# A change to a kernel

A Trainium2 kernel in raw Bass. Each change is traced through the code before it is run; then its result is given, and at the end why.

## The inputs

From the reference program:

~~~python
D_MODEL = 1024
BATCH = 1
SEQ = 256
DEPTH = 2
CTX_LEN = 256
GRID_W = 64
HG_HEADS = 4
HG_DK = 128
HG_DV = 128
HG_WIDTH = HG_HEADS * HG_DK
POOL_WINDOWS = (2, 4, 8, 16)
POOL_GROUPS = len(POOL_WINDOWS)
POOL_WIDTH = 512
POOL_GD = POOL_WIDTH // POOL_GROUPS
D_FF = 2816
CHUNK = 64
N_MOD = 9
EPS = 1e-6
IN_SIZES = (HG_WIDTH, HG_WIDTH, HG_WIDTH, HG_HEADS * HG_DV, HG_HEADS * HG_DV, POOL_WIDTH, D_MODEL, D_MODEL)
IN_COLS = sum(IN_SIZES)
IN_SPLITS = tuple(int(s) for s in np.cumsum(IN_SIZES)[:-1])
kernel_name = 'hgrn2_pool_macaron_hybrid'
_drawn_inputs = setup_inputs
def setup_inputs(seed: int = 0) -> dict:
    key = jax.random.key(seed)
    ks = jax.random.split(key, 19)
    nrm = lambda k, shape, s: jax.random.normal(k, shape, jnp.float32) * s
    return {
        'x': nrm(ks[0], (BATCH, SEQ, D_MODEL), 1.0),
        'c': nrm(ks[1], (BATCH, D_MODEL), 1.0),
        'ctx': nrm(ks[2], (BATCH, CTX_LEN, D_MODEL), 1.0),
        'c_ctx': nrm(ks[3], (D_MODEL,), 1.0),
        'ada_w': nrm(ks[4], (DEPTH, D_MODEL, N_MOD * D_MODEL), D_MODEL ** -0.5),
        'ada_b': nrm(ks[5], (DEPTH, N_MOD * D_MODEL), 0.02),
        'norm_w': 1.0 + nrm(ks[6], (DEPTH, 3, D_MODEL), 0.02),
        'ffn_wg': nrm(ks[7], (DEPTH, 2, D_MODEL, D_FF), D_MODEL ** -0.5),
        'ffn_wu': nrm(ks[8], (DEPTH, 2, D_MODEL, D_FF), D_MODEL ** -0.5),
        'ffn_wd': nrm(ks[9], (DEPTH, 2, D_FF, D_MODEL), D_FF ** -0.5),
        'w_in': nrm(ks[10], (DEPTH, D_MODEL, IN_COLS), D_MODEL ** -0.5),
        'lower_bounds': nrm(ks[11], (2, DEPTH, HG_WIDTH), 0.5),
        'hg_norm_w': 1.0 + nrm(ks[12], (DEPTH, HG_HEADS * HG_DV), 0.02),
        'pool_w': nrm(ks[13], (DEPTH, POOL_GROUPS, POOL_GD, POOL_GD), POOL_GD ** -0.5),
        'pool_scale': 1.0 + nrm(ks[14], (DEPTH, POOL_WIDTH), 0.02),
        'w_branch_a': nrm(ks[15], (DEPTH, HG_HEADS * HG_DV, D_MODEL), (HG_HEADS * HG_DV) ** -0.5),
        'w_branch_b': nrm(ks[16], (DEPTH, POOL_WIDTH, D_MODEL), POOL_WIDTH ** -0.5),
        'w_out': nrm(ks[17], (DEPTH, D_MODEL, D_MODEL), D_MODEL ** -0.5),
        'final_norm_w': 1.0 + nrm(ks[18], (D_MODEL,), 0.02),
    }
def setup_inputs(seed=0):
    import zlib
    import numpy as np
    out = dict(_drawn_inputs(seed))
    spreads = {}
    factors = {'ctx': 5.795,
     'c_ctx': 4.887,
     'norm_w': 2.801,
     'lower_bounds': 8.0,
     'hg_norm_w': 8.0,
     'pool_scale': 6.244,
     'final_norm_w': 2.903}
    for name, (base, spread) in spreads.items():
        noise = np.random.default_rng([zlib.crc32(name.encode()), seed]).standard_normal(out[name].shape)
        drawn = base * np.exp(spread * noise) if base else spread * noise
        out[name] = __import__('jax').numpy.asarray(drawn.astype(out[name].dtype))
    for name, factor in factors.items():
        out[name] = (out[name] * factor).astype(out[name].dtype)
    return out
~~~

## The kernel

This version passes the check below. Parts that the changes do not touch are left out, as marked.

~~~python
from contextlib import ExitStack
import numpy as np
import concourse.bass as bass
import concourse.mybir as mybir
from concourse.alu_op_type import AluOpType as ALU
ACT = mybir.ActivationFunctionType
F32 = mybir.dt.float32
F32R = mybir.dt.float32r
BF16 = mybir.dt.bfloat16
U8 = mybir.dt.uint8
P = 128
D = 1024
ND = D // P
TOK = 256
ALL = 2 * TOK
NLAYER = 2
NMOD = 9
NF = 2816 // P
PARTS = (8, 8, 6)
NH = 4
NG = 4
WINDOWS = (2, 4, 8, 16)
GRID_W = 64
EPS = 1e-6
UNIT = 1024
RING = 4
AHEAD = 3
START = 2 * ND
NLEVEL = 7
STEP_CROSS, STEP_STATE = NLEVEL + 1, NLEVEL + 2
NSTEP = NLEVEL + 3
FFN_UNITS = 2 * NF + len(PARTS) * ND
MIX_UNITS = 4 + 4 + 3 * 6 + 6 + 2 * ND + ND
LAYER_UNITS = 2 * FFN_UNITS + MIX_UNITS
N_UNITS = START + NLAYER * LAYER_UNITS
FFN_ADA = NF + 2 * ND
N_ADA = NLAYER * NMOD * ND - START
C_NORM = 0
C_ADAB = C_NORM + NLAYER * 3 * ND
C_HGW = C_ADAB + NLAYER * NMOD * ND
C_PSC = C_HGW + NLAYER * NH
C_LB = C_PSC + NLAYER * NG
C_FIN = C_LB + 2 * NLAYER * NH
N_COLS = C_FIN + ND
def ffn_base(layer, which):
    return START + layer * LAYER_UNITS + which * (FFN_UNITS + MIX_UNITS)
def mix_base(layer):
    return START + layer * LAYER_UNITS + FFN_UNITS
def ada_plan():
    plan, at = {}, 0
    for key, n in (((0, "ffn0"), FFN_ADA), ((0, "mix"), ND + 4), ((0, "ffn1"), FFN_ADA),
                   ((1, "ffn0"), FFN_ADA), ((1, "mix"), 2)):
        plan[key] = (at, n)
        at += n
    assert at == N_ADA
    return plan
ADA = ada_plan()
def program(nc, resid_in, c_in, c_cols_in, cols_in, poolw_in, box_in, masks_in, ident_in, weights, adaw, out):
    with ExitStack() as stack:
        sem = lambda name: stack.enter_context(nc.semaphore(name))
        at = [16640]
        def sb(name, shape, dt=F32, where=None):
            size = int(np.prod(shape[1:])) * mybir.dt.size(dt)
            offset = at[0] if where is None else where
            if where is None:
                at[0] += (size + 31) // 32 * 32
            return nc.alloc_sbuf_tensor_at(name, list(shape), dt, offset=offset), offset
        raw, raw_at = sb("raw", [P, RING, UNIT])
        w_lo, _ = sb("w_lo", [P, RING, ND, P], F32R, raw_at)
        w_hi, _ = sb("w_hi", [P, RING, ND, P], F32R)
        ada_raw, _ = sb("ada_raw", [P, 2, D])
        silu_c, _ = sb("silu_c", [P, 2, D])
        junk, _ = sb("junk", [P, 2, D], BF16)
        u_hi, u_hi_at = sb("u_hi", [P, ND, ALL], F32R)
        u_lo, _ = sb("u_lo", [P, ND, ALL], F32R)
        h, _ = sb("h", [P, ND, ALL])
        hid_hi, hid_hi_at = sb("hid_hi", [P, 8, ALL], F32R)
        hid_lo, hid_lo_at = sb("hid_lo", [P, 8, ALL], F32R)
        a_hi, a_lo = hid_hi[:, 0:4, :], hid_lo[:, 0:4, :]
        p_hi, p_lo = hid_hi[:, 4:8, :], hid_lo[:, 4:8, :]
        box = [sb(f"box{s}", [P, 2, NG, TOK], F32, at_)[0]
               for s, at_ in enumerate((hid_hi_at + 8192, hid_lo_at + 8192))]
        S, T, A, AX, scan_at = [], [], [], [], []
        for par in range(2):
            t, where = sb(f"S{par}", [P, 4, ALL])
            scan_at.append(where)
            S.append(t)
            T.append(sb(f"T{par}", [P, 2, ALL])[0])
            A.append(sb(f"A{par}", [P, 2, 2 * TOK])[0])
            AX.append(sb(f"AX{par}", [P, 2, TOK])[0])
        v, v_at = sb("v", [P, 4, NH * P])
        masks_f, _ = sb("masks_f", [P, NLEVEL, P], F32, v_at)
        gs, _ = sb("gs", [P, 2, ALL])
        sig_a, sig_a_at = sb("sig_a", [P, ND, ALL])
        m_hi, _ = sb("m_hi", [P, ND, ALL], F32R, scan_at[0])
        m_lo, _ = sb("m_lo", [P, ND, ALL], F32R, sig_a_at)
        silu_t, _ = sb("silu_t", [P, 2, ALL], F32, scan_at[0])
        hid_t, _ = sb("hid_t", [P, 2, ALL], F32, scan_at[0] + 4096)
        pv, _ = sb("pv", [P, 4, NG * P], F32, scan_at[0])
        dpool, _ = sb("dpool", [P, NG, ALL], F32, scan_at[0] + 8192)
        sq, _ = sb("sq", [P, 2, ALL], F32, scan_at[1])
        sq_sum, _ = sb("sq_sum", [P, ALL], F32, scan_at[1] + 4096)
        diag, _ = sb("diag", [P, ALL // P, P], F32, scan_at[1] + 6144)
        norm_t, _ = sb("norm_t", [P, 4, ALL], F32, scan_at[1] + 8192)
        sig_b, _ = sb("sig_b", [P, 2, ALL], F32, scan_at[1])
        mix_t, _ = sb("mix_t", [P, 2, 2, ALL], F32, scan_at[1] + 4096)
        start_w = [sb(f"start_w{n}", [P, START // 2, UNIT], F32, at_)[0] for n, at_ in enumerate((u_hi_at, hid_hi_at))]
        start_rows, _ = sb("start_rows", [P, 4, 512], F32, scan_at[1] + 8192)
        head_t, _ = sb("head_t", [P, 2, ALL])
        r_cols, _ = sb("r_cols", [P, 2, ALL // P])
        c_cols, _ = sb("c_cols", [P, ND, 2])
        cols, _ = sb("cols", [P, N_COLS])
        mod, _ = sb("mod", [P, 2, NLAYER * NMOD * ND])
        scale_c, _ = sb("scale_c", [P, 2, ND])
        shift_c, _ = sb("shift_c", [P, 2, ND])
        gate_c, _ = sb("gate_c", [P, 2, ND])
        lb_e, _ = sb("lb_e", [P, 4, NLAYER * 2 * NH])
        lb, _ = sb("lb", [P, 2, NLAYER, NH])
        one_lb, _ = sb("one_lb", [P, 2, NLAYER, NH])
        masks, _ = sb("masks", [P, NLEVEL, P], U8)
        ident, _ = sb("ident", [P, P])
        ones, _ = sb("ones", [P, P])
        eps_c, _ = sb("eps_c", [P, 1])
        sqrt_junk, _ = sb("sqrt_junk", [P, 1])
        poolw, _ = sb("poolw", [P, NG, P])
        assert at[0] <= 229344, at[0]
        bank = [stack.enter_context(nc.psum_tensor(f"bank{i}", [P, 512], F32)) for i in range(8)]
# ... lines 128 to 131 left out
        s_used = sem("units_multiplied")
# ... lines 133 to 156 left out
        s_uhi = sem("u_hi_ready")
        s_ulo = sem("u_lo_ready")
        s_chain = sem("vector_chain")
        s_proj = sem("projection_out")
        s_vout = sem("v_out")
        s_sga = sem("sig_a_out")
        s_prep = sem("operands_ready")
        s_score = sem("scored")
        s_merge = sem("merged")
        s_cross = sem("cross_copied")
        s_av = sem("head_out")
        s_hsq = sem("head_squared")
        s_x1 = sem("head_weighted")
        s_hss = sem("head_total")
# ... lines 171 to 180 left out
        s_pmm = sem("pool_products")
        s_phi = sem("p_hi_ready")
        s_plo = sem("p_lo_ready")
        s_sgb = sem("sig_b_out")
        s_mt = sem("merge_a")
        s_mg = sem("branches_merged")
        s_fin = sem("out_rows")
        s_out = sem("out_stored")
        def view(t, offset, *dims):
            whole = t[:]
            return bass.AP(whole.tensor, offset, [[whole.ap[0][0], P]] + [list(x) for x in dims])
        def streams(ntok):
            return range(ntok // TOK)
        def span(s):
            return slice(s * TOK, (s + 1) * TOK)
        block = stack.enter_context(nc.Block())
        @block.sync
        def _(sp):
            sp.dma_start(c_cols[:], c_cols_in).then_inc(s_ccland, 16)
            for k in range(ND):
                sp.dma_start(start_w[k // 4][:, 2 * (k % 4):2 * (k % 4) + 2, :],
                             weights[2 * k:2 * k + 2].rearrange("a p n -> p a n")).then_inc(s_start[k], 16)
                if k == ND // 2:
                    sp.dma_start(h[:], resid_in).then_inc(s_hland, 16)
            for u in range(RING):
                sp.dma_start(raw[:, u, :], weights[START + u]).then_inc(s_raw[u], 16)
            with sp.Fori(START // RING + 1, N_UNITS // RING) as i:
                for j in range(RING):
                    sp.wait_ge(s_used, i * RING + (j - RING + 1))
                    sp.dma_start(raw[:, j, :], weights[bass.ds(i * RING + j, 1)].rearrange("a p n -> (a p) n")
                                 ).then_inc(s_raw[j], 16)
            for d in range(ND):
                sp.wait_ge(s_fin, d + 1)
                sp.dma_start(out[:, d, :], sig_a[:, d, 0:TOK]).then_inc(s_out, 16)
            sp.wait_ge(s_out, 16 * ND)
        @block.gpsimd
        def _(pool):
            pool.memset(ones[:], 1.0).then_inc(s_const, 1)
            pool.memset(eps_c[:], EPS).then_inc(s_const, 1)
            pool.wait_ge(s_diag, 1)
            pool.dma_start(silu_c[:], c_in.partition_broadcast(P)).then_inc(s_cland, 16)
            for n in range(2):
                pool.dma_start(ada_raw[:, n, :], adaw[n]).then_inc(s_aland[n], 16)
            pool.dma_start(masks_f[:], masks_in).then_inc(s_mland, 16)
            def load(first, count):
                with pool.Fori(first // 2, (first + count) // 2) as i:
                    for j in range(2):
                        pool.wait_ge(s_ada, i * 4 + 2 * j)
                        pool.dma_start(ada_raw[:, j, :], adaw[bass.ds(i * 2 + j, 1)].rearrange("a p n -> (a p) n")
                                       ).then_inc(s_aland[j], 16)
            def mixer_tables(layer):
                pool.wait_ge(s_used, mix_base(layer))
                if layer:
                    pool.wait_ge(s_pmm, NG * layer)
                for s in range(2):
                    pool.dma_start(box[s][:], box_in[s]).then_inc(s_box, 16)
                pool.dma_start(poolw[:], poolw_in[layer]).then_inc(s_box, 16)
            load(2, ADA[(0, "mix")][0] - 2)
            mixer_tables(0)
            load(ADA[(0, "mix")][0], ADA[(1, "mix")][0] - ADA[(0, "mix")][0])
            mixer_tables(1)
            load(*ADA[(1, "mix")])
        @block.tensor
        def _(pe):
            def half(ps, slot, k0, k1, hi, lo, unit_wait, chunk_wait=None, done=False, start=None, stop=None):
                if unit_wait is not None:
                    pe.wait_ge(s_lo, unit_wait - START)
                for k in range(k0, k1):
                    if chunk_wait is not None:
                        pe.wait_ge(chunk_wait[0], chunk_wait[1] + k + 1)
                    first = k == k0 if start is None else start and k == k0
                    last = k == k1 - 1 if stop is None else stop and k == k1 - 1
                    pe.matmul(ps, w_hi[:, slot, k, :], hi(k), start=first, stop=False)
                    pe.matmul(ps, w_hi[:, slot, k, :], lo(k), start=False, stop=False)
                    mm = pe.matmul(ps, w_lo[:, slot, k, :], hi(k), start=False, stop=last)
                if done:
                    mm.then_inc(s_used, 1)
            def totals(ps, squares, nt):
                for t in range(nt // P):
                    mm = pe.matmul(ps[:, t:t + 1], squares[:, t * P:(t + 1) * P], ones[:, 0:1],
                                   start=True, stop=True)
                return mm
            def start_columns():
                pe.wait_ge(s_load, 32)
                for b in range(START):
                    if b % 4 == 0:
                        pe.wait_ge(s_rows, b // 4 + 1)
                    mm = pe.matmul(bank[6][:, 2 * b:2 * b + 2], start_rows[0:2, b // 4, b % 4 * P:(b % 4 + 1) * P],
                                   ident[0:2, 0:2], start=True, stop=True)
                mm.then_inc(s_cols, 1)
            def norm_total(n):
                nt = norm_tok(n)
                pe.wait_ge(s_sqs, (ND + 1) * (n + 1))
                totals(bank[4], sq_sum, nt).then_inc(s_ssq, 1)
                if n == 0:
                    start_columns()
                pe.wait_ge(s_diag, n + 1)
                pe.matmul(bank[5][:, 0:nt], ones[:], view(diag, 0, [1, nt]), start=True, stop=True).then_inc(s_bc, 1)
# ... lines 279 to 297 left out
                def up(i, b):
                    pe.wait_ge(s_up_free, i * 2 + (hid + b + 1))
                    for j in (2 * b, 2 * b + 1):
                        half(bank[j][:, 0:ntok], j, 0, ND, hi, lo, i * 4 + (base + j + 1), done=True)
# ... lines 302 to 318 left out
                    res += ND
            def scan_step(layer, head, step):
                n = layer * NH + head
                Sh = S[head % 2]
                ps = bank[6 if step == STEP_STATE else 4 + step % 2]
                pe.wait_ge(s_prep, NSTEP * n + step + 1)
                tiles = range(2 * (ffn_tok(layer, 1) // TOK))
                if step == STEP_STATE:
                    for a in range(2):
                        k0 = TOK + a * P
                        pe.matmul(ps[:, a * TOK:(a + 1) * TOK], Sh[:, 0, k0:k0 + P], Sh[:, 2, 0:TOK],
                                  start=True, stop=False)
                        mm = pe.matmul(ps[:, a * TOK:(a + 1) * TOK], Sh[:, 3, k0:k0 + P], Sh[:, 1, 0:TOK],
# ... lines 332 to 338 left out
                else:
                    for t in tiles:
                        if step == 0:
                            mm = pe.matmul(ps[:, t * P:(t + 1) * P], Sh[:, 2, t * P:(t + 1) * P],
                                           Sh[:, 1, t * P:(t + 1) * P], start=True, stop=True)
                            continue
                        hb = 1 << (step - 1)
                        for key, query, side in ((0, 2, hb), (3, 1, 0)):
                            cut = [2 * hb, P // (2 * hb)], [1, hb]
                            mm = pe.matmul(view(ps, t * P + side, *cut), Sh[:, key, t * P:(t + 1) * P],
                                           view(Sh, query * ALL + t * P + side, *cut), start=True, stop=True)
                mm.then_inc(s_score, 1)
            def head_out(layer, head):
                n = layer * NH + head
                par = head % 2
                vh = lambda tile: v[:, tile, head * P:(head + 1) * P]
                pe.wait_ge(s_merge, (NLEVEL + 1) * (n + 1))
                pe.wait_ge(s_cross, 2 * (n + 1))
                pe.wait_ge(s_proj, 6 * (n + 1))
                o = bank[7]
                for a in range(2):
                    pe.matmul(o[:, 0:TOK], vh(a), A[par][:, 0, a * TOK:(a + 1) * TOK], start=(a == 0), stop=False)
                for a in range(2):
                    mm = pe.matmul(o[:, 0:TOK], vh(2 + a), AX[par][:, a, :], start=False, stop=(a == 1))
                if ffn_tok(layer, 1) == ALL:
                    for a in range(2):
                        mm = pe.matmul(o[:, TOK:ALL], vh(2 + a), A[par][:, 1, a * TOK:(a + 1) * TOK],
                                       start=(a == 0), stop=(a == 1))
                mm.then_inc(s_av, 1)
            def head_total(layer, head):
                n = layer * NH + head
                pe.wait_ge(s_hsq, n + 1)
                totals(bank[6], head_t[:, 0, :], ffn_tok(layer, 1)).then_inc(s_hss, 1)
            def head_spread(layer, head):
                n = layer * NH + head
                nt = ffn_tok(layer, 1)
                pe.wait_ge(s_hdg, n + 1)
                pe.matmul(bank[6][:, 0:nt], ones[:], head_t[:, 0, 0:nt], start=True, stop=True).then_inc(s_hbc, 1)
            def natural(ps0, unit, j, ntile, half_of=(0, 2), u_wait=None):
                slot = unit % RING
# ... lines 379 to 502 left out
        def _(act):
            tables = [0]
            def split_next(base, i, j):
                act.wait_ge(s_used, i * 4 + (base + j - RING + 1) if i is not None else base + j - RING + 1)
                landed = (base + j - START) // RING + 1
                act.wait_ge(s_raw[j % RING], ((i + landed) if i is not None else landed) * 16)
                act.activation(view(w_hi, (j % RING) * UNIT, [1, UNIT]), raw[:, j % RING, :], ACT.Copy
                               ).then_inc(s_hi, 1)
            def square(n, i, d, res):
                nt = norm_tok(n)
                at4 = (lambda x: i * 4 + x) if i is not None else (lambda x: x)
                act.wait_ge(s_res, at4(4 + res + d + 1))
                if n or d:
                    act.wait_ge(s_sqs, at4((ND + 1) * n + d))
                src = h[:, bass.ds(at4(d), 1), 0:nt].rearrange("p a n -> p (a n)")
                act.activation(sq[:, d % 2, 0:nt], src, ACT.Square).then_inc(s_sq, 1)
            def load_sqrt():
                tables[0] += 1
                act.activation(sqrt_junk[:], eps_c[:], ACT.Sqrt).then_inc(s_table, 1)
                act.wait_ge(s_table, tables[0])
# ... lines 523 to 538 left out
            def ffn(layer, which, n_norm):
# ... lines 540 to 548 left out
                for part, n in enumerate(PARTS):
                    with act.Fori(0, n // 2) as i:
                        for b in range(2):
# ... lines 552 to 556 left out
                            act.activation(hid_hi[:, bass.ds(i * 2 + b, 1), 0:nt].rearrange("p a n -> p (a n)"),
                                           hid_t[:, b, 0:nt], ACT.Copy).then_inc(s_hid_hi, 1)
                    base += 2 * n
                    hid += n
# ... lines 561 to 576 left out
                    base += ND
            def proj(layer, head, which, ps, nt):
                par = head % 2
                if which == 0:
                    if layer * NH + head >= 2:
                        act.wait_ge(s_x1, layer * NH + head - 1)
                    act.activation(S[par][:, 1, 0:nt], ps[:, 0:nt], ACT.Silu).then_inc(s_proj, 1)
                elif which == 3:
                    act.activation(gs[:, par, 0:nt], ps[:, 0:nt], ACT.Silu).then_inc(s_proj, 1)
                else:
                    act.activation(T[par][:, which - 1, :], ps[:], ACT.Sigmoid).then_inc(s_proj, 1)
                    act.activation(S[par][:, 0 if which == 1 else 3, :], ps[:], ACT.Sigmoid, scale=-1.0
                                   ).then_inc(s_proj, 1)
            def head_std(n, nt):
                act.wait_ge(s_hss, n + 1)
                act.activation(r_cols[:, 1, 0:nt // P], bank[6][:, 0:nt // P], ACT.Sqrt, bias=eps_c[:],
                               scale=1.0 / P).then_inc(s_hstd, 1)
            def head_hi(layer, head, nt):
                act.wait_ge(s_at, layer * NH + head + 1)
                act.activation(a_hi[:, head, 0:nt], head_t[:, 1, 0:nt], ACT.Copy).then_inc(s_ahi, 1)
            def mixer(layer, n_norm):
                nt = ffn_tok(layer, 1)
                base = mix_base(layer)
                norm(n_norm)
                for j in range(4):
                    if j == 3:
                        split_next(base, None, j + AHEAD)
                        act.wait_ge(s_used, base + 4)
                        for t in range(4):
                            ins = act.activation(v[:, t, :], bank[t][:], ACT.Copy)
                        ins.then_inc(s_vout, 1)
                    else:
                        split_next(base, None, j + AHEAD)
                base += 4
                for j in range(4):
                    split_next(base, None, j + AHEAD)
                    act.wait_ge(s_used, base + j + 1)
                    proj(layer, 0, j, bank[4 + j], nt if j in (0, 3) else ALL)
                base += 4
                for head in range(NH):
                    n = layer * NH + head
                    par = head % 2
                    for piece in range(12):
                        j = piece // 2
                        if piece % 2:
                            split_next(base + j - (base + j) % 4, None, (base + j) % 4 + AHEAD)
                            act.wait_ge(s_used, base + j + 1)
                            if head < NH - 1:
                                if j < 4:
                                    proj(layer, head + 1, j, bank[j], nt if j in (0, 3) else ALL)
                                else:
                                    act.activation(sig_a[:, 2 * head + j - 4, 0:nt], bank[j - 4][:, 0:nt],
                                                   ACT.Sigmoid).then_inc(s_sga, 1)
                            elif j < 2:
                                act.activation(sig_a[:, 2 * head + j, 0:nt], bank[j][:, 0:nt], ACT.Sigmoid
# ... lines 632 to 634 left out
                        if piece == STEP_CROSS:
                            act.wait_ge(s_score, NSTEP * n + STEP_CROSS + 1)
                            for s in streams(nt):
                                ins = act.activation(A[par][:, s, P:3 * P], bank[4][:, span(s)], ACT.Copy)
                            ins.then_inc(s_cross, 1)
                        elif piece == STEP_STATE:
                            act.wait_ge(s_score, NSTEP * n + STEP_STATE + 1)
                            act.activation(AX[par][:], bank[6][:].rearrange("p (a t) -> p a t", a=2), ACT.Copy
                                           ).then_inc(s_cross, 1)
# ... lines 644 to 651 left out
                for t in range(nt // P):
                    ins = act.activation(pv[:, t, :], bank[t][:], ACT.Copy)
                ins.then_inc(s_pvo, 1)
                head_hi(layer, NH - 1, nt)
                for g in range(NG):
                    act.wait_ge(s_dmm, layer * NG + g + 1)
                    act.activation(dpool[:, g, 0:nt], bank[g][:, 0:nt], ACT.Copy).then_inc(s_dout, 1)
                psc = lambda g: cols[:, C_PSC + layer * NG + g:C_PSC + layer * NG + g + 1]
                for g in range(NG):
                    act.wait_ge(s_pmm, layer * NG + g + 1)
                    act.activation(p_hi[:, g, 0:nt], bank[4 + g][:, 0:nt], ACT.Copy, scale=psc(g)).then_inc(s_phi, 1)
                with act.Fori(0, ND // 2) as i:
                    for b in range(2):
                        split_next(base, i, 2 * b + AHEAD)
                        act.wait_ge(s_used, i * 4 + (base + 2 * b + 1))
                        act.wait_ge(s_mg, i * 2 + (layer * ND + b + 1))
                        act.activation(sig_b[:, b, 0:nt], bank[4 * b][:, 0:nt], ACT.Sigmoid).then_inc(s_sgb, 1)
                        split_next(base, i, 2 * b + AHEAD + 1)
                        act.wait_ge(s_mg, i * 2 + (layer * ND + b + 3))
                        act.activation(m_hi[:, bass.ds(i * 2 + b, 1), 0:nt].rearrange("p a n -> p (a n)"),
                                       sig_a[:, bass.ds(i * 2 + b, 1), 0:nt].rearrange("p a n -> p (a n)"), ACT.Copy
                                       ).then_inc(s_uhi, 1)
                base += 2 * ND
                load_sqrt()
                with act.Fori(0, ND // 4) as i:
                    for j in range(4):
                        split_next(base, i, j + AHEAD)
                        square(n_norm + 1, i, j, res_count(layer, 0) + len(PARTS) * ND)
# ... lines 680 to 697 left out
        def _(dve):
            chain = [0]
            def link(ins):
                chain[0] += 1
                ins.then_inc(s_chain, 1)
                dve.wait_ge(s_chain, chain[0])
            def split_lo(base, i, j):
                dve.wait_ge(s_hi, i * 4 + (base + j + 1 - START) if i is not None else base + j + 1 - START)
                dve.tensor_tensor(view(w_lo, (j % RING) * UNIT, [1, UNIT]), raw[:, j % RING, :],
                                  view(w_hi, (j % RING) * UNIT, [1, UNIT]).bitcast(F32), ALU.subtract
                                  ).then_inc(s_lo, 1)
            def ada_pair(pair, first):
                for j in range(2):
                    dve.wait_ge(s_aland[j], (pair + first // 2 + 1) * 16)
                    for s in range(2):
                        dve.wait_ge(s_ada, pair * 4 + (2 * (first + j) + s + 1))
                        dve.scalar_tensor_tensor(
                            out=junk[:, s, :], in0=ada_raw[:, j, :], scalar=1.0, in1=silu_c[:, s, :],
                            op0=ALU.mult, op1=ALU.mult,
                            accum_out=mod[:, s, bass.ds(pair * 2 + (START + first + j), 1)]).then_inc(s_ada, 1)
            def column(t, k, layer):
                return view(cols, C_ADAB + (layer * NMOD + k) * ND, [0, 2], [1, ND])
            def mod_of(layer, k):
                at0 = (layer * NMOD + k) * ND
                return mod[:, :, at0:at0 + ND]
            def norm_columns(layer, k0, norm_i):
                if layer or k0:
                    dve.wait_ge(s_ada, 2 + 2 * ((layer * NMOD + k0 + 2) * ND - START))
                link(dve.tensor_tensor(scale_c[:], mod_of(layer, k0 + 1), column(cols, k0 + 1, layer), ALU.add))
                link(dve.scalar_tensor_tensor(out=scale_c[:], in0=scale_c[:], scalar=1.0,
                                              in1=view(cols, C_NORM + (layer * 3 + norm_i) * ND, [0, 2], [1, ND]),
                                              op0=ALU.add, op1=ALU.mult))
                link(dve.tensor_tensor(shift_c[:], mod_of(layer, k0), column(cols, k0, layer), ALU.add))
            def gate_columns(layer, k, factor):
                dve.wait_ge(s_ada, 2 + 2 * ((layer * NMOD + k + 1) * ND - START))
                link(dve.tensor_tensor(gate_c[:], mod_of(layer, k), column(cols, k, layer), ALU.add))
                link(dve.tensor_scalar(gate_c[:], gate_c[:], factor, None, ALU.mult))
            def spread(std, into, offset, nt):
                link(dve.reciprocal(std, std))
                tiles = nt // P
                cell_at = bass.AP(std.tensor, std.offset, [list(std.ap[0]), [1, tiles], [0, P]])
                return dve.tensor_tensor(view(into, offset, [P, tiles], [1, P]),
                                         view(ident, 0, [0, tiles], [1, P]), cell_at, ALU.mult)
            def clear_sum(n):
                dve.memset(sq_sum[:, 0:norm_tok(n)], 0.0).then_inc(s_sqs, 1)
            def add_squares(n, i, d):
                nt = norm_tok(n)
                at4 = (lambda x: i * 4 + x) if i is not None else (lambda x: x)
                dve.wait_ge(s_sq, at4(ND * n + d + 1))
                dve.wait_ge(s_sqs, at4((ND + 1) * n + d + 1))
                dve.tensor_tensor(sq_sum[:, 0:nt], sq_sum[:, 0:nt], sq[:, d % 2, 0:nt], ALU.add).then_inc(s_sqs, 1)
# ... lines 749 to 762 left out
                def scaled(d):
                    for s in streams(nt):
                        ins = dve.scalar_tensor_tensor(out=norm_t[:, d % 4, span(s)], in0=h[:, d, span(s)],
                                                       scalar=scale_c[:, s, d:d + 1], in1=bank[5][:, span(s)],
                                                       op0=ALU.mult, op1=ALU.mult)
                    ins.then_inc(s_nt, 1)
# ... lines 769 to 781 left out
            def residual(d, ps, nt):
                for s in streams(nt):
                    hd = h[:, bass.ds(d, 1), span(s)].rearrange("p a n -> p (a n)")
                    ins = dve.scalar_tensor_tensor(
                        out=hd, in0=ps[:, span(s)],
                        scalar=gate_c[:, s, bass.ds(d, 1)], in1=hd, op0=ALU.mult, op1=ALU.add)
                ins.then_inc(s_res, 1)
# ... lines 789 to 853 left out
            def prepare_head(layer, head):
                par = head % 2
                n = layer * NH + head
                lb_of = lambda d: lb[:, d, layer, head:head + 1]
                one_of = lambda d: one_lb[:, d, layer, head:head + 1]
                dve.wait_ge(s_proj, 6 * n + 5)
                for d in range(2):
                    dve.tensor_scalar(T[par][:, d, :], T[par][:, d, :], one_of(d), lb_of(d), ALU.mult, ALU.add)
                    key = S[par][:, 3 * d, :]
                    ins = dve.tensor_scalar(key, key, one_of(d), None, ALU.mult)
                link(ins)
                nt = ffn_tok(layer, 1)
                dve.tensor_tensor(S[par][:, 2, 0:nt], S[par][:, 0, 0:nt], S[par][:, 3, 0:nt], ALU.add
                                  ).then_inc(s_prep, 1)
            def prepare_step(n, step):
                Sh, Th = S[n % 2], T[n % 2]
                nt = ffn_tok(n // NH, 1)
                if step == 1:
                    link(dve.tensor_tensor(Sh[:, 2, 0:nt], Sh[:, 1, 0:nt], Th[:, 0, 0:nt], ALU.mult))
                    dve.tensor_tensor(Sh[:, 1, 0:nt], Sh[:, 1, 0:nt], Th[:, 1, 0:nt], ALU.mult).then_inc(s_prep, 1)
                    return
                hb = 1 << (step - 2)
                nb = ALL // (2 * hb)
                def carry(array, arrays, side, tokens, d):
                    at0 = array * ALL + side * hb
                    cut = [ALL, arrays], [2 * hb, tokens // (2 * hb)]
                    t = view(Sh, at0, *cut, [1, hb])
                    return dve.tensor_tensor(t, t, view(Th, d * ALL + (1 - side) * hb, *cut, [0, hb]), ALU.mult)
                if nt == ALL:
                    carry(0, 2, 0, ALL, 0)
                else:
                    carry(0, 1, 0, ALL, 0)
                    carry(1, 1, 0, nt, 1)
                if nt == ALL:
                    ins = carry(2, 2, 1, ALL, 0)
                else:
                    carry(2, 1, 1, nt, 0)
                    ins = carry(3, 1, 1, ALL, 1)
                ins.then_inc(s_prep, 1)
            def double_totals(n, step):
                hb = 1 << (step - 2)
                dve.wait_ge(s_prep, NSTEP * n + step + 1)
                both = lambda side: view(T[n % 2], side * hb, [ALL, 2], [2 * hb, ALL // (2 * hb)])
                link(dve.tensor_tensor(both(0), both(0), both(1), ALU.mult))
            def head_diag(n, nt):
                dve.wait_ge(s_hstd, n + 1)
                spread(r_cols[:, 1, 0:nt // P], head_t, 0, nt).then_inc(s_hdg, 1)
            def head_gate(n, nt):
                dve.wait_ge(s_hbc, n + 1)
                dve.tensor_tensor(head_t[:, 1, 0:nt], head_t[:, 1, 0:nt], bank[6][:, 0:nt], ALU.mult
                                  ).then_inc(s_at, 1)
            def head_lo(layer, head, nt):
                dve.wait_ge(s_ahi, layer * NH + head + 1)
                dve.tensor_tensor(a_lo[:, head, 0:nt], head_t[:, 1, 0:nt], a_hi[:, head, 0:nt].bitcast(F32),
                                  ALU.subtract).then_inc(s_head, 1)
            def merge(layer, head, step):
                par = head % 2
                ns = ffn_tok(layer, 1) // TOK
                dst = view(A[par], 0, [2 * TOK, ns], [TOK + P, 2], [1, P])
                src = view(bank[4 + step % 2], 0, [2 * P, ns], [P, 2], [1, P])
                if step == 0:
                    dve.tensor_tensor(dst, src, view(ident, 0, [0, ns], [0, 2], [1, P]), ALU.mult).then_inc(s_merge, 1)
                else:
                    dve.copy_predicated(dst, view(masks, (step - 1) * P, [0, ns], [0, 2], [1, P]), src
                                        ).then_inc(s_merge, 1)
            def mixer(layer, n_norm):
# ... lines 920 to 929 left out
                base += 8
                prepare_head(layer, 0)
                for head in range(NH):
                    n = n0 + head
                    par = head % 2
                    for piece in range(12):
                        if piece % 2:
                            j = piece // 2
                            split_lo(base + j - (base + j) % 4, None, (base + j) % 4 + AHEAD)
                        if piece < NSTEP:
                            dve.wait_ge(s_score, NSTEP * n + piece + 1)
                            if piece < NSTEP - 1:
                                dve.wait_ge(s_prep, NSTEP * n + piece + 1)
                                if 1 <= piece <= NLEVEL + 1:
                                    dve.wait_ge(s_merge, (NLEVEL + 1) * n + piece)
                                prepare_step(n, piece + 1)
                            if piece <= NLEVEL:
                                merge(layer, head, piece)
                            if 1 <= piece <= NLEVEL:
                                double_totals(n, piece + 1)
                            if head and piece == 0:
                                head_diag(n - 1, nt)
                            if head and piece == 2:
                                head_gate(n - 1, nt)
                            if head and piece == 3:
                                head_lo(layer, head - 1, nt)
                        elif piece == NSTEP:
                            if head < NH - 1:
                                prepare_head(layer, head + 1)
                        else:
                            dve.wait_ge(s_av, n + 1)
                            dve.wait_ge(s_proj, 6 * (n + 1))
                            dve.wait_ge(s_hsq, n + 1)
                            hgw = cols[:, C_HGW + layer * NH + head:C_HGW + layer * NH + head + 1]
                            dve.scalar_tensor_tensor(out=head_t[:, 1, 0:nt], in0=bank[7][:, 0:nt], scalar=hgw,
                                                     in1=gs[:, par, 0:nt], op0=ALU.mult, op1=ALU.mult
                                                     ).then_inc(s_x1, 1)
# ... lines 967 to 970 left out
                psc = lambda g: cols[:, C_PSC + layer * NG + g:C_PSC + layer * NG + g + 1]
                for g in range(NG):
                    dve.wait_ge(s_phi, layer * NG + g + 1)
                    dve.scalar_tensor_tensor(out=p_lo[:, g, 0:nt], in0=bank[4 + g][:, 0:nt], scalar=psc(g),
                                             in1=p_hi[:, g, 0:nt].bitcast(F32), op0=ALU.mult, op1=ALU.subtract
                                             ).then_inc(s_plo, 1)
                with dve.Fori(0, ND // 2) as i:
                    for b in range(2):
                        split_lo(base, i, 2 * b + AHEAD)
                        split_lo(base, i, 2 * b + AHEAD + 1)
                        dve.wait_ge(s_used, i * 4 + (base + 2 * b + 2))
                        sa = sig_a[:, bass.ds(i * 2 + b, 1), 0:nt].rearrange("p a n -> p (a n)")
                        dve.tensor_tensor(mix_t[:, b, 0, 0:nt], sa, bank[4 * b + 1][:, 0:nt], ALU.mult)
                        dve.wait_ge(s_sgb, i * 2 + (layer * ND + b + 1))
                        dve.tensor_tensor(mix_t[:, b, 1, 0:nt], sig_b[:, b, 0:nt], bank[4 * b + 2][:, 0:nt],
                                          ALU.mult).then_inc(s_mt, 1)
                        dve.wait_ge(s_mt, i * 2 + (layer * ND + b + 1))
                        dve.tensor_tensor(sa, mix_t[:, b, 0, 0:nt], mix_t[:, b, 1, 0:nt], ALU.add).then_inc(s_mg, 1)
                        dve.wait_ge(s_uhi, i * 2 + (u_count(n_norm) + ND + b + 1))
                        dve.tensor_tensor(
                            m_lo[:, bass.ds(i * 2 + b, 1), 0:nt].rearrange("p a n -> p (a n)"), sa,
                            m_hi[:, bass.ds(i * 2 + b, 1), 0:nt].rearrange("p a n -> p (a n)").bitcast(F32),
                            ALU.subtract).then_inc(s_ulo, 1)
                    if layer == 0:
                        ada_pair(i, ada_at)
                base += 2 * ND
                gate_columns(layer, 5, 1.0)
                norm_columns(layer, 6, 2)
                clear_sum(n_norm + 1)
                with dve.Fori(0, ND // 4) as i:
                    for j in range(4):
                        dve.wait_ge(s_used, i * 4 + (base + j + 1))
                        residual(i * 4 + j, bank[4 + j], nt)
                        split_lo(base, i, j + AHEAD)
                        add_squares(n_norm + 1, i, j)
            dve.memset(scale_c[:], 0.0).then_inc(s_up_free, 2)
            dve.memset(shift_c[:], 0.0).then_inc(s_res, 4)
            dve.memset(gate_c[:], 0.0).then_inc(s_mg, 2)
            dve.memset(lb[:], 0.0).then_inc(s_ada, 2)
            dve.wait_ge(s_load, 32)
# ... lines 1011 to 1041 left out
def ffn_tok(layer, which):
    return TOK if layer == NLAYER - 1 and which == 1 else ALL
def hid_count(layer, which):
    return (2 * layer + which) * NF
def res_count(layer, which):
    return layer * (2 * len(PARTS) + 1) * ND + which * (len(PARTS) + 1) * ND
def norm_res(n):
    return res_count(n // 3, 0) + (0, len(PARTS) * ND, (len(PARTS) + 1) * ND)[n % 3]
def norm_tok(n):
    return ALL if n < 3 * NLAYER - 1 else TOK
def u_count(n):
    return ND * (n + n // 3 + (n % 3 == 2))
def kernel(x, c, ctx, c_ctx, ada_w, ada_b, norm_w, ffn_wg, ffn_wu, ffn_wd, w_in, lower_bounds,
# ... lines 1055 to 1062 left out
    def columns(w):
        return w.reshape(ND, P, -1, P).transpose(2, 1, 0, 3).reshape(-1, P, UNIT)
    def wide(w):
        return w.reshape(4, 2, P, 512).transpose(0, 2, 1, 3).reshape(4, P, UNIT)
# ... lines 1067 to 1097 left out
    def box_1d(n, w):
        m = np.zeros((n, n), np.float64)
        for i in range(n):
            lo, hi = max(i - w // 2, 0), min(i + w - w // 2, n)
            m[i, lo:hi] = 1.0 / (hi - lo)
        return m
# ... lines 1104 to 1119 left out
    for name, a in arrays.items():
        arrays[name] = a = np.ascontiguousarray(a)
        args.append(nc.dram_tensor(name, a.shape, mybir.dt.from_np(a.dtype), kind="ExternalInput").ap())
    out = nc.dram_tensor("out", (P, ND, TOK), F32, kind="ExternalOutput").ap()
# ... lines 1124 to 1127 left out
~~~

## The check

Each version is built for the chip and then run in the instruction-level simulator with its race detector on. The run must end, and the outputs must be finite and agree with the reference within bounds. A version can fail by a data race, a semaphore race, a deadlock, NaN or inf, wrong values, a read of memory that it has not written, or a refusal by the build. The simulator fills memory that was never written with NaN and refuses most reads of bytes that still belong to an earlier tile. The race detector takes semaphore waits and drains, with what follows from them, as order. Queue order serves between TensorE's matmuls and transposes, except in the row-tile case below; on another engine it does not order a compute instruction's write after an earlier compute instruction's read, whatever the distance. It also counts as data races, when nothing orders them, two engines on one PSUM bank and 32-partition quadrant, reads included; two matmuls from different row tiles of one tiling mode into one bank and quadrant; and two Pool instructions in which different Q7 cores both read or both write the same 16 partitions, the cores being counted from each operand's start partition. A wait on an engine's compute instruction covers its earlier compute instructions. Most reads of SBUF or PSUM bytes last written under another tensor's name are refused, padding included.

## Change 1, to the kernel above

~~~diff
--- before.py
+++ after.py
@@ -80,6 +80,7 @@
         p_hi, p_lo = hid_hi[:, 4:8, :], hid_lo[:, 4:8, :]
         box = [sb(f"box{s}", [P, 2, NG, TOK], F32, at_)[0]
                for s, at_ in enumerate((hid_hi_at + 8192, hid_lo_at + 8192))]
+        mixed, _ = sb("mixed", [P, 2, 2, ALL], F32, hid_hi_at + 8192)
         S, T, A, AX, scan_at = [], [], [], [], []
         for par in range(2):
             t, where = sb(f"S{par}", [P, 4, ALL])
@@ -161,6 +162,7 @@
         s_vout = sem("v_out")
         s_sga = sem("sig_a_out")
         s_prep = sem("operands_ready")
+        s_mix = sem("directions_mixed")
         s_score = sem("scored")
         s_merge = sem("merged")
         s_cross = sem("cross_copied")
@@ -229,17 +231,15 @@
                         pool.dma_start(ada_raw[:, j, :], adaw[bass.ds(i * 2 + j, 1)].rearrange("a p n -> (a p) n")
                                        ).then_inc(s_aland[j], 16)
             def mixer_tables(layer):
-                pool.wait_ge(s_used, mix_base(layer))
-                if layer:
-                    pool.wait_ge(s_pmm, NG * layer)
+                pool.wait_ge(s_score, NSTEP * (layer * NH + NH - 1) + NLEVEL + 1)
                 for s in range(2):
                     pool.dma_start(box[s][:], box_in[s]).then_inc(s_box, 16)
                 pool.dma_start(poolw[:], poolw_in[layer]).then_inc(s_box, 16)
-            load(2, ADA[(0, "mix")][0] - 2)
+            ahead = ADA[(0, "mix")][0] + 6
+            load(2, ahead - 2)
             mixer_tables(0)
-            load(ADA[(0, "mix")][0], ADA[(1, "mix")][0] - ADA[(0, "mix")][0])
+            load(ahead, N_ADA - ahead)
             mixer_tables(1)
-            load(*ADA[(1, "mix")])
         @block.tensor
         def _(pe):
             def half(ps, slot, k0, k1, hi, lo, unit_wait, chunk_wait=None, done=False, start=None, stop=None):
@@ -322,6 +322,8 @@
                 Sh = S[head % 2]
                 ps = bank[6 if step == STEP_STATE else 4 + step % 2]
                 pe.wait_ge(s_prep, NSTEP * n + step + 1)
+                if 1 <= step <= NLEVEL:
+                    pe.wait_ge(s_mix, NLEVEL * n + step)
                 tiles = range(2 * (ffn_tok(layer, 1) // TOK))
                 if step == STEP_STATE:
                     for a in range(2):
@@ -342,11 +344,9 @@
                             mm = pe.matmul(ps[:, t * P:(t + 1) * P], Sh[:, 2, t * P:(t + 1) * P],
                                            Sh[:, 1, t * P:(t + 1) * P], start=True, stop=True)
                             continue
-                        hb = 1 << (step - 1)
-                        for key, query, side in ((0, 2, hb), (3, 1, 0)):
-                            cut = [2 * hb, P // (2 * hb)], [1, hb]
-                            mm = pe.matmul(view(ps, t * P + side, *cut), Sh[:, key, t * P:(t + 1) * P],
-                                           view(Sh, query * ALL + t * P + side, *cut), start=True, stop=True)
+                        here = slice(t * P, (t + 1) * P)
+                        mm = pe.matmul(ps[:, here], mixed[:, step % 2, 0, here], mixed[:, step % 2, 1, here],
+                                       start=True, stop=True)
                 mm.then_inc(s_score, 1)
             def head_out(layer, head):
                 n = layer * NH + head
@@ -587,6 +587,15 @@
                     act.activation(T[par][:, which - 1, :], ps[:], ACT.Sigmoid).then_inc(s_proj, 1)
                     act.activation(S[par][:, 0 if which == 1 else 3, :], ps[:], ACT.Sigmoid, scale=-1.0
                                    ).then_inc(s_proj, 1)
+            def mix_directions(n, step, nt):
+                act.wait_ge(s_prep, NSTEP * n + step + 1)
+                act.wait_ge(s_score, NSTEP * n + step - 1)
+                hb = 1 << (step - 1)
+                for m, (array, other) in enumerate(((0, 3), (1, 2))):
+                    ins = act.activation(view(mixed, (step % 2 * 2 + m) * ALL, [2 * hb, nt // (2 * hb)], [hb, 2], [1, hb]),
+                                         view(S[n % 2], array * ALL, [2 * hb, nt // (2 * hb)],
+                                              [(other - array) * ALL + hb, 2], [1, hb]), ACT.Copy)
+                ins.then_inc(s_mix, 1)
             def head_std(n, nt):
                 act.wait_ge(s_hss, n + 1)
                 act.activation(r_cols[:, 1, 0:nt // P], bank[6][:, 0:nt // P], ACT.Sqrt, bias=eps_c[:],
@@ -618,6 +627,8 @@
                     par = head % 2
                     for piece in range(12):
                         j = piece // 2
+                        if piece < NLEVEL:
+                            mix_directions(n, piece + 1, nt)
                         if piece % 2:
                             split_next(base + j - (base + j) % 4, None, (base + j) % 4 + AHEAD)
                             act.wait_ge(s_used, base + j + 1)
@@ -660,17 +671,25 @@
                 for g in range(NG):
                     act.wait_ge(s_pmm, layer * NG + g + 1)
                     act.activation(p_hi[:, g, 0:nt], bank[4 + g][:, 0:nt], ACT.Copy, scale=psc(g)).then_inc(s_phi, 1)
-                with act.Fori(0, ND // 2) as i:
-                    for b in range(2):
-                        split_next(base, i, 2 * b + AHEAD)
-                        act.wait_ge(s_used, i * 4 + (base + 2 * b + 1))
-                        act.wait_ge(s_mg, i * 2 + (layer * ND + b + 1))
-                        act.activation(sig_b[:, b, 0:nt], bank[4 * b][:, 0:nt], ACT.Sigmoid).then_inc(s_sgb, 1)
-                        split_next(base, i, 2 * b + AHEAD + 1)
-                        act.wait_ge(s_mg, i * 2 + (layer * ND + b + 3))
-                        act.activation(m_hi[:, bass.ds(i * 2 + b, 1), 0:nt].rearrange("p a n -> p (a n)"),
-                                       sig_a[:, bass.ds(i * 2 + b, 1), 0:nt].rearrange("p a n -> p (a n)"), ACT.Copy
-                                       ).then_inc(s_uhi, 1)
+                def merged_hi(d):
+                    act.wait_ge(s_mg, d + (layer * ND + 3))
+                    act.activation(m_hi[:, bass.ds(d, 1), 0:nt].rearrange("p a n -> p (a n)"),
+                                   sig_a[:, bass.ds(d, 1), 0:nt].rearrange("p a n -> p (a n)"), ACT.Copy
+                                   ).then_inc(s_uhi, 1)
+                def gate_b(i, b, before):
+                    split_next(base, i, 2 * b + AHEAD)
+                    act.wait_ge(s_used, i * 4 + (base + 2 * b + 1))
+                    act.wait_ge(s_mg, i * 2 + (layer * ND + b + 1))
+                    act.activation(sig_b[:, b, 0:nt], bank[4 * b][:, 0:nt], ACT.Sigmoid).then_inc(s_sgb, 1)
+                    if before is not None:
+                        merged_hi(before)
+                    split_next(base, i, 2 * b + AHEAD + 1)
+                gate_b(0, 0, None)
+                gate_b(0, 1, 0)
+                with act.Fori(1, ND // 2) as i:
+                    gate_b(i, 0, i * 2 - 1)
+                    gate_b(i, 1, i * 2)
+                merged_hi(ND - 1)
                 base += 2 * ND
                 load_sqrt()
                 with act.Fori(0, ND // 4) as i:
@@ -937,13 +956,17 @@
                             j = piece // 2
                             split_lo(base + j - (base + j) % 4, None, (base + j) % 4 + AHEAD)
                         if piece < NSTEP:
-                            dve.wait_ge(s_score, NSTEP * n + piece + 1)
+                            if 1 <= piece <= NLEVEL:
+                                dve.wait_ge(s_mix, NLEVEL * n + piece)
+                            else:
+                                dve.wait_ge(s_score, NSTEP * n + piece + 1)
                             if piece < NSTEP - 1:
                                 dve.wait_ge(s_prep, NSTEP * n + piece + 1)
                                 if 1 <= piece <= NLEVEL + 1:
                                     dve.wait_ge(s_merge, (NLEVEL + 1) * n + piece)
                                 prepare_step(n, piece + 1)
                             if piece <= NLEVEL:
+                                dve.wait_ge(s_score, NSTEP * n + piece + 1)
                                 merge(layer, head, piece)
                             if 1 <= piece <= NLEVEL:
                                 double_totals(n, piece + 1)
@@ -974,25 +997,34 @@
                     dve.scalar_tensor_tensor(out=p_lo[:, g, 0:nt], in0=bank[4 + g][:, 0:nt], scalar=psc(g),
                                              in1=p_hi[:, g, 0:nt].bitcast(F32), op0=ALU.mult, op1=ALU.subtract
                                              ).then_inc(s_plo, 1)
-                with dve.Fori(0, ND // 2) as i:
-                    for b in range(2):
-                        split_lo(base, i, 2 * b + AHEAD)
-                        split_lo(base, i, 2 * b + AHEAD + 1)
-                        dve.wait_ge(s_used, i * 4 + (base + 2 * b + 2))
-                        sa = sig_a[:, bass.ds(i * 2 + b, 1), 0:nt].rearrange("p a n -> p (a n)")
-                        dve.tensor_tensor(mix_t[:, b, 0, 0:nt], sa, bank[4 * b + 1][:, 0:nt], ALU.mult)
-                        dve.wait_ge(s_sgb, i * 2 + (layer * ND + b + 1))
-                        dve.tensor_tensor(mix_t[:, b, 1, 0:nt], sig_b[:, b, 0:nt], bank[4 * b + 2][:, 0:nt],
-                                          ALU.mult).then_inc(s_mt, 1)
-                        dve.wait_ge(s_mt, i * 2 + (layer * ND + b + 1))
-                        dve.tensor_tensor(sa, mix_t[:, b, 0, 0:nt], mix_t[:, b, 1, 0:nt], ALU.add).then_inc(s_mg, 1)
-                        dve.wait_ge(s_uhi, i * 2 + (u_count(n_norm) + ND + b + 1))
-                        dve.tensor_tensor(
-                            m_lo[:, bass.ds(i * 2 + b, 1), 0:nt].rearrange("p a n -> p (a n)"), sa,
-                            m_hi[:, bass.ds(i * 2 + b, 1), 0:nt].rearrange("p a n -> p (a n)").bitcast(F32),
-                            ALU.subtract).then_inc(s_ulo, 1)
-                    if layer == 0:
+                def merged_lo(d):
+                    dve.wait_ge(s_uhi, d + (u_count(n_norm) + ND + 1))
+                    dve.tensor_tensor(
+                        m_lo[:, bass.ds(d, 1), 0:nt].rearrange("p a n -> p (a n)"),
+                        sig_a[:, bass.ds(d, 1), 0:nt].rearrange("p a n -> p (a n)"),
+                        m_hi[:, bass.ds(d, 1), 0:nt].rearrange("p a n -> p (a n)").bitcast(F32),
+                        ALU.subtract).then_inc(s_ulo, 1)
+                def merge_branches(i, b, before):
+                    split_lo(base, i, 2 * b + AHEAD)
+                    if before is not None:
+                        merged_lo(before)
+                    split_lo(base, i, 2 * b + AHEAD + 1)
+                    dve.wait_ge(s_used, i * 4 + (base + 2 * b + 2))
+                    sa = sig_a[:, bass.ds(i * 2 + b, 1), 0:nt].rearrange("p a n -> p (a n)")
+                    dve.tensor_tensor(mix_t[:, b, 0, 0:nt], sa, bank[4 * b + 1][:, 0:nt], ALU.mult)
+                    dve.wait_ge(s_sgb, i * 2 + (layer * ND + b + 1))
+                    dve.tensor_tensor(mix_t[:, b, 1, 0:nt], sig_b[:, b, 0:nt], bank[4 * b + 2][:, 0:nt],
+                                      ALU.mult).then_inc(s_mt, 1)
+                    dve.wait_ge(s_mt, i * 2 + (layer * ND + b + 1))
+                    dve.tensor_tensor(sa, mix_t[:, b, 0, 0:nt], mix_t[:, b, 1, 0:nt], ALU.add).then_inc(s_mg, 1)
+                    if b and layer == 0:
                         ada_pair(i, ada_at)
+                merge_branches(0, 0, None)
+                merge_branches(0, 1, 0)
+                with dve.Fori(1, ND // 2) as i:
+                    merge_branches(i, 0, i * 2 - 1)
+                    merge_branches(i, 1, i * 2)
+                merged_lo(ND - 1)
                 base += 2 * ND
                 gate_columns(layer, 5, 1.0)
                 norm_columns(layer, 6, 2)
~~~

### Trace

1. Hunks in order.
- `mixed`, `[P, 2, 2, ALL]` F32, is laid at `hid_hi_at + 8192`.
- Semaphore `s_mix` is added.
- `mixer_tables` waits on `s_score` instead of `s_used`/`s_pmm`, and the `load` calls are split at `ahead`.
- `scan_step` waits on `s_mix` for steps 1 to 7. One matmul per tile from `mixed` replaces two from `Sh`, into banks 4 and 5.
- ACT gains `mix_directions`, called at the head of pieces 0 to 6.
- The ACT branch loop is skewed by one `d` (`gate_b`, `merged_hi`), over `sig_b`, `m_hi`, `s_sgb`, `s_uhi`.
- DVE waits on `s_mix` before `prepare_step` in pieces 1 to 7, and on `s_score` before `merge`.
- The DVE branch loop is skewed likewise (`merge_branches`, `merged_lo`), over `mix_t`, `sig_a`, `m_lo`, `s_mt`, `s_mg`, `s_ulo`.

2. Bytes of `mixed`. The size is 2·2·512·4 = 8192 bytes, and `hid_hi` is 8·512·4 = 16384. So `mixed` ends with `hid_hi` and covers `hid_hi[:, 4:8]` and `box[0]`. `at[0]` does not grow. Step 1 writes slot 1, step 2 slot 0; columns 0..nt-1 of both arrays are written under the name `mixed` before PE reads `here`. The name rule is met.

3. Does the single matmul give the old selected values? The old pairs were key 0 with query 2 for output side 1, and key 3 with query 1 for side 0. `view(S[n % 2], array * ALL, ..., [(other - array) * ALL + hb, 2], [1, hb])` takes side 0 from array 0 and side 1 from array 3 for keys, and side 0 from array 1 and side 1 from array 2 for queries. At hb = 64 the furthest key element is 3·512 + 64 + 384 + 63 = 2047, inside the 2048 of a row. A cross-side product inside a block is then 0·2 or 3·1, as before. Same-side entries change, but a forward/backward split at width hb takes only cross-side ones through `masks`. The values agree; the operands are SBUF with three free dimensions, the shape `carry` already uses.

4. Reuse of `mixed` slots. Step s overwrites the slot of step s−2, whose score brings `s_score` to 10n + s − 1. That is exactly `act.wait_ge(s_score, NSTEP * n + step - 1)`. For step 1 of the next head the wait is 10n, past step 7 of the previous head. The reuse is ordered.

5. Can `prepare_step` now overwrite `S` under a reader? In pieces 1 to 7 the only reader of `S` is ACT, and `dve.wait_ge(s_mix, NLEVEL * n + piece)` covers it. Step 0 is read by PE, and piece 0 takes the `else` wait on `s_score`. Banks 4/5 stay guarded: preparation of step s still follows `s_merge` ≥ 8n + s − 1, so merge s−2 is done. No race here.

6. Do the new waits close a cycle? Trace head 0, layer 0 (n = 0), with `base` the value after both `base += 4`.
- `prepare_head` brings `s_prep` to 1.
- ACT piece 0: `mix_directions(0, 1)` waits `s_prep` ≥ 2 and `s_score` ≥ 0.
- PE step 0 runs and `s_score` becomes 1. DVE piece 0 is even, so it has no `split_lo`; it runs `prepare_step(0, 1)`, `s_prep` = 2, then `merge` 0.
- ACT writes `mixed` and `s_mix` = 1. PE step 1 may run.
- ACT piece 1: the first call is `mix_directions(n, 2, nt)`, with `act.wait_ge(s_prep, NSTEP * n + step + 1)`, that is `s_prep` ≥ 3.
- The third `s_prep` increment is `prepare_step(n, 2)` in DVE piece 1.
- DVE piece 1 is odd and opens with `split_lo(base + j - (base + j) % 4, None, (base + j) % 4 + AHEAD)`, j = 0. This is unit base + 3, with wait `s_hi` ≥ base + 4 − START.

7. Is unit base + 3 already split by ACT at that moment? The projection loop before the heads runs `split_next(base, None, j + AHEAD)` for j = 0..3 on the old base, ending at old base + 6 = base + 2. The split of base + 3 is the `split_next` in ACT piece 1, after `if piece < NLEVEL: mix_directions(n, piece + 1, nt)`. Each `split_next` adds one to `s_hi`, and `split_lo` demands one count per unit, so `s_hi` stands at base + 3 − START, one short.
ACT therefore waits for DVE's third `s_prep`, and DVE waits for ACT's next `s_hi`. ACT is a strict FIFO per the Trainium skill's PSUM page, and each stream meets its wait before the instruction the other needs.

8. Could anything else break the cycle? PE does not increment `s_prep` or `s_hi`. PE finishes step 1 at most and then waits for `s_prep` ≥ 3. Nothing printed adds to `s_prep` besides `prepare_head` and `prepare_step`. In the old text ACT piece 1 reached `split_next` with no `s_prep` wait before it, which kept the streams free. The cycle stands for every timing.

9. Pool queue. `FFN_ADA` = 22 + 16 = 38, so `ahead` = 44 and N_ADA = 128. Pair 21 (rows 42, 43) waits for `s_ada` ≥ 84 and 86, that is 42 rows consumed. The mixer takes 12 rows, 8 of them in the branch loop, so 4 (38 to 41) go elsewhere in left-out DVE lines. That gives 42 without needing the tables. `mixer_tables(0)` waits for `s_score` ≥ 38, after the last read of `mixed` in that layer; `poolw` for layer 1 is covered by later PE work. This part holds on what is printed.

10. Skewed branch loops. ACT order: split 3, `sig_b` 0, split 4, split 5, `sig_b` 1, `m_hi` 0, split 6. DVE order: lo 3, lo 4, merge 0, lo 5, `m_lo` 0, lo 6, merge 1. `m_hi` 0 waits `s_mg` ≥ 3, which with the initial 2 is merge 0. For i = 1, `m_hi` 1 waits for merge 1 ahead of split 8, and DVE needs split 8 only after `m_lo` 1. The last `merged_hi(7)` and `merged_lo(7)` close the counts. `mix_t[:, 0]` at d = 2 is rewritten after `s_uhi` for d = 1, which implies both earlier adds. PE's bank waits are left out; the printed side shows no fault.

11. Weighing. The reuse of `mixed`, the in-place `S` updates, the table loads and the skewed loops close on their waits. The cycle in the first head's piece 1 is certain and precedes all mixer output. Forecast: ACT stops at `s_prep` ≥ 3, DVE at the `s_hi` wait for unit base + 3, and the run deadlocks.

Verdict before the run: it deadlocks (chance of passing: 3 in 100).

### Result

The version deadlocked.

~~~text
DeadlockException: Deadlock detected!
simulate(): machine quiescent with 6 timeline(s) still parked — deadlock:
  Core 0: DVE waits for ACT, ACT waits for DVE.
  The program has branches, so an instruction said to be still to come may never run.
  Core 0: DVE is stuck at I-10413 (TensorTensor, kernel.py:725): hi_ready (Sem112) is 79 and must be >= 80. ACT I-7050 (Activation, kernel.py:509) would add 1, but comes 4 instructions after I-7045, where ACT is stuck; 152 more instructions would add to it.
  Core 0: ACT is stuck at I-7045 (EventSemaphore, just before kernel.py:595): operands_ready (Sem146) is 2 and must be >= 3. DVE I-10418 (TensorTensor, kernel.py:900) would add 1, but comes 3 instructions after I-10413, where DVE is stuck; 77 more instructions would add to it.
  Core 0: PE is stuck at I-1467 (EventSemaphore, just before kernel.py:348): operands_ready (Sem146) is 2 and must be >= 3. DVE I-10418 (TensorTensor, kernel.py:900) would add 1, but comes 3 instructions after I-10413, where DVE is stuck; 77 more instructions would add to it.
  Core 0: SP is stuck at I-14533 (FusedRegOps, just before kernel.py:212): units_multiplied (Sem114) is 93 and must be >= 94. PE I-1483 (Matmult, kernel.py:255) would add 1, but comes 16 instructions after I-1467, where PE is stuck; 154 more instructions would add to it.
  Core 0: PL is stuck at I-223 (DMACopy, kernel.py:236): scored (Sem148) is 2 and must be >= 38. PE I-1471 (Matmult, kernel.py:348) would add 1, but comes 4 instructions after I-1467, where PE is stuck; 77 more instructions would add to it.
~~~

## Trying a fix

Step 7 found this: ACT is stuck at `s_prep` 2 of 3 and DVE at `s_hi` 79 of 80, unit base + 3. In odd pieces `split_next` has to come before `mix_directions`; PE, SP and Pool only follow.

~~~diff
--- before.py
+++ after.py
@@ -628,8 +628,9 @@
                     for piece in range(12):
                         j = piece // 2
+                        if piece % 2:
+                            split_next(base + j - (base + j) % 4, None, (base + j) % 4 + AHEAD)
                         if piece < NLEVEL:
                             mix_directions(n, piece + 1, nt)
                         if piece % 2:
-                            split_next(base + j - (base + j) % 4, None, (base + j) % 4 + AHEAD)
                             act.wait_ge(s_used, base + j + 1)
                             if head < NH - 1:
~~~

ACT raises `s_hi` to 80 before it waits for the third `s_prep`, so DVE passes `split_lo` and prepares step 2; pieces 3 and 5 follow alike. No count changes, and `split_next` needs only units finished in earlier pieces. The risk is left-out ACT work: a `head_std` after piece 0, or a `head_hi` after piece 3, would make a second cycle with DVE. The DVE pieces make earlier places likely. Chance of passing: 76 in 100.

The patched version passed the check.

The pass confirms step 7's cycle and that no left-out `head_std` or `head_hi`, places the forecast guessed at, closes another; the patched version was not run on a chip. The patch cures the fault. "has to come before" is too strong: by the printed order, `split_lo` behind `prepare_step` on DVE would also open the cycle (not run). Odd-piece mixing gives up starting before `split_next`'s `s_used` and `s_raw` waits.

## Why change 1 failed

The messages show the deciding rule: each engine takes its stream in order, so an increment that stands behind a blocked wait cannot arrive. The strict ScalarE and VectorE queues of the Trainium skill's PSUM page agree with it. Before the change, ACT's `split_next` in an odd piece stood behind no wait for that piece's `prepare_step`. No increment arrives from elsewhere, so a chip would hang too (not run).

The trace in hindsight. Steps 6 and 7 decided it, and the failing run confirms them. Step 8's claim that PE cannot help also holds, since PE is parked on the same `s_prep` count. Step 9's "holds on what is printed" claimed too much, for it rested partly on left-out lines: that rows 38 to 41 are consumed without the tables was inferred from 12 − 8 = 4. Step 10 left PE's bank waits unseen.

The failing run settles the first: Pool is parked on `s_score` ≥ 38 in `mixer_tables(0)`, past the load of rows 42 and 43, so rows 38 to 41 had been consumed without the tables. It never reached the branch loops of step 10. The patched version keeps both unchanged, so its pass settles the doubt of step 10 too for the checker.

To carry over. When a new wait is put into an engine's stream, list the increments that stand behind it, and check that the engine expected to satisfy the wait does not need one of them first, directly or through another engine.
